# A change to a kernel

A Trainium2 kernel in raw Bass. Each change is traced through the code before it is run; then its result is given, and at the end why.

## The inputs

From the reference program:

~~~python
D_MODEL = 1024
BATCH = 1
SEQ = 256
DEPTH = 1
N_MEM = 256
EPS = 1e-6
GLA_HEADS = 4
GLA_DK = D_MODEL // 16
GLA_DV = D_MODEL // 8
GLA_RANK = 16
GLA_GATE_NORMALIZER = 16.0
GLA_CHUNK = 64
MOBA_HEADS = 4
MOBA_DH = D_MODEL // 16
MOBA_BLOCK = 256
MOBA_TOPK = 3
MOBA_QBLOCK = 128
MEM_HEADS = 4
MEM_DH = D_MODEL // 16
GLA_QK_W = GLA_HEADS * GLA_DK
GLA_V_W = GLA_HEADS * GLA_DV
MOBA_W = MOBA_HEADS * MOBA_DH
MEM_W = MEM_HEADS * MEM_DH
D_MIX = GLA_V_W + MOBA_W + MEM_W
IN_SPLITS = (GLA_QK_W, GLA_QK_W, GLA_V_W, GLA_V_W, GLA_RANK, MOBA_W, MOBA_W, MOBA_W, MEM_W)
D_IN = sum(IN_SPLITS)
N_GROUPS = 4
EXPERTS_PER_GROUP = 8
N_EXPERTS = N_GROUPS * EXPERTS_PER_GROUP
MOE_TOPK = 2
MOE_FF = D_MODEL // 2
MOE_BLOCK = 128
DEPTH_2 = 2
N_MIXERS = 2
N_ATTN_LAYERS = (DEPTH_2 + 1) // 2
N_SSM_LAYERS = DEPTH_2 // 2
HEAD_DIM = 64
N_HEADS = D_MODEL // (2 * HEAD_DIM)
Q_BLOCK = 128
REL_BUCKETS = 32
REL_MAX_DIST = 128
GROUP_CH = 16
GROUPS = D_MODEL // GROUP_CH
SSM_STATE = 64
def setup_inputs(seed=0):
    out = dict(first_inputs(seed))
    for name, value in second_inputs(seed + 1).items():
        if name != "x":
            out[name + "_2"] = value
    return out
def setup_inputs(seed=0):
    import zlib
    import numpy as np
    out = dict(_drawn_inputs(seed))
    spreads = {}
    factors = {'mem_norm_g': 8.0,
     'gla_out_norm_g': 22.44,
     'moba_q_norm_g': 31.181,
     'moba_k_norm_g': 27.407,
     'mem_q_norm_g': 8.0,
     'mem_k_norm_g': 8.0,
     'b_router_group': 51.615,
     'b_router_expert': 24.718,
     'ssm_lam_re_2': 200.0,
     'ssm_c_re_2': 123.528,
     'ssm_c_im_2': 124.536,
     'ssm_b_glu_2': 64.0,
     'b_gla_gk': 3.259,
     'ffn_norm_g': 7.601,
     'attn_subln_g_2': 43.768,
     'ssm_lam_im_2': 33.328,
     'ssm_log_dt_2': 37.248,
     'ssm_b_re_2': 45.736,
     'ssm_b_im_2': 45.584,
     'norm_g_2': 8.0,
     'attn_lam_2': 8.0,
     'rel_bias_2': 5.897,
     'ple_w_gate_2': 3.753}
    for name, (base, spread) in spreads.items():
        noise = np.random.default_rng([zlib.crc32(name.encode()), seed]).standard_normal(out[name].shape)
        drawn = base * np.exp(spread * noise) if base else spread * noise
        out[name] = jnp.asarray(drawn.astype(out[name].dtype))
    for name, factor in factors.items():
        out[name] = (out[name] * factor).astype(out[name].dtype)
    return out
~~~

## The kernel

This version passes the check below. Parts that the changes do not touch are left out, as marked.

~~~python
from contextlib import ExitStack
import math
import numpy as np
import concourse.bass as bass
from concourse import mybir
F32 = mybir.dt.float32
U32 = mybir.dt.uint32
I32 = mybir.dt.int32
F32R = mybir.dt.float32r
ALU = mybir.AluOpType
ACT = mybir.ActivationFunctionType
AX = mybir.AxisListType
T = 256
D = 1024
NSLOT = 7
SCR = 20500
UNIT = 3072
NEXP = 32
CAP = 64
FF_TILES = 22
NEG = -1e30
MAGIC = 12582912.0
TWO_PI = 2.0 * math.pi
SMALL = [
    ("attn_g", 8), ("mem_g", 8), ("ffn_g", 8), ("b_gk", 2), ("gla_g", 1), ("mbq_g", 1), ("mbk_g", 1),
    ("mq_g", 1), ("mk_g", 1), ("norm_g", 128), ("subln_g", 1), ("lam_re", 32), ("lam_im", 32),
    ("log_dt", 32), ("ssm_d", 8), ("b_glu", 16), ("lamv", 256), ("rbias", 36), ("w_r", 288),
    ("w_gk", 256), ("relb", 16),
]
CONST = [
    ("ident", 128), ("anti", 128), ("onesD", 128), ("onesB", 128), ("ones128", 128), ("mask", 128), ("tiew", 8),
    ("eps", 1), ("zero", 1), ("halfpi", 1), ("scanm", 256), ("tvec", 256), ("bucket", 512), ("cut", 512),
    ("before", 128), ("ones", 128),
]
def columns(table):
    at, out = 0, {}
    for name, n in table:
        out[name] = (at, at + n)
        at += n
    return out, at
SCOL, NSC = columns(SMALL)
CCOL, NCC = columns(CONST)
class Eng:
    def __init__(self, name, sem):
        self.name, self.sem, self.n, self.q, self.seen = name, sem, 0, [], {}
    def wait(self, *toks):
        for t in toks:
            if t is None:
                continue
            sem, v = t
            if self.seen.get(id(sem), 0) >= v:
                continue
            self.seen[id(sem)] = v
            self.q.append(lambda e, sem=sem, v=v: e.wait_ge(sem, v))
    def do(self, fn, *toks, inc=True):
        self.wait(*toks)
        if inc:
            self.n += 1
            self.q.append(lambda e: fn(e).then_inc(self.sem, 1))
            return (self.sem, self.n)
        self.q.append(fn)
        return None
    def enter(self, sem):
        self.saved = (self.sem, self.n, self.q, self.seen)
        self.sem, self.n, self.q, self.seen = sem, 0, [], {}
    def leave(self, flag):
        part = self.q
        self.sem, self.n, self.q, self.seen = self.saved
        def body(e):
            v = e.value_load(flag)
            with e.If(v != 0):
                for f in part:
                    f(e)
        self.q.append(body)
    @property
    def last(self):
        return (self.sem, self.n) if self.n else None
def program(nc, A, out, stage):
    with ExitStack() as ctx, ExitStack() as ctx_areas:
        def sb(name, shape, dt=F32):
            return ctx.enter_context(nc.sbuf_tensor(name, shape, dt))
        def sem(name):
            return ctx.enter_context(nc.semaphore(name))
        pe, act, dve, pool = (Eng(n, sem("s_" + n)) for n in ("pe", "act", "dve", "pool"))
        ring = sb("ring", [128, NSLOT, UNIT])
        s_ring = [sem(f"s_ring{i}") for i in range(NSLOT)]
        xT = sb("xT", [128, 8, T])
        hT = sb("hT", [128, 8, T])
        sq = sb("sq", [128, 8, T])
        small = sb("small", [128, NSC])
        cst = sb("cst", [128, NCC])
        rstd = sb("rstd", [128, 2, 2 * T])
        flag = sb("flag", [1, 1], I32)
        area = {"n": 0}
        def part(kind):
            if "ctx" in area:
                area["ctx"].close()
            c = area["ctx"] = ctx_areas.enter_context(ExitStack())
            area["n"] += 1
            n = area["n"]
            get = lambda name, shape, dt: c.enter_context(nc.sbuf_tensor(f"{name}{n}", shape, dt))
            if kind == "scr":
                area["scr"] = get("scr", [128, SCR], F32)
            else:
                for name, shape in (("gu", [128, 2, 2, 2048]), ("dn", [128, 3, 2, 1024]), ("hx", [128, 2, 8, T]),
                                    ("hh", [128, 2, 2, T])):
                    area[name] = get(name, shape, F32R)
        acc = ctx.enter_context(nc.psum_tensor("acc", [128, 4, 512], F32))
        wkt = [ctx.enter_context(nc.psum_tensor(f"wk{i}", [128, 512], F32)) for i in range(4)]
        def sm(name, a=0, b=None):
            s, e = SCOL[name]
            return small[:, s + a:(e if b is None else s + b)]
        def cs(name, a=0, b=None):
            s, e = CCOL[name]
            return cst[:, s + a:(e if b is None else s + b)]
        units = []
        released = {}
        branch = {}
        s_ringb = [sem(f"s_ringb{i}") for i in range(NSLOT)]
        def unit(src, ncols):
            n = len(units)
            units.append((src, ncols))
            if branch.get("on"):
                s = (n + branch["at"]) % NSLOT
                return n, ring[:, s, 0:ncols], (s_ringb[s], 16 * (n // NSLOT + 1))
            s = n % NSLOT
            return n, ring[:, s, 0:ncols], (s_ring[s], 16 * (n // NSLOT + 1))
        def release(n, tok):
            released[n] = tok
        def chunk(src):
            n, w, t = unit(src, 2048)
            return n, w.rearrange("p (k n) -> p k n", k=8), t
        loads = []
        def load(dst, src, *toks):
            s = sem(f"s_ld{len(loads)}")
            loads.append(s)
            act.wait(*toks)
            act.q.append(lambda e: e.dma_start(dst, src).then_inc(s, 16))
            return (s, 16)
        wk_free = [None] * 4
        wk_at = [0]
        wk_n = [4]
        def bank():
            i = wk_at[0] % wk_n[0]
            wk_at[0] += 1
            free = wk_free[i]
            assert free != "busy"
            wk_free[i] = "busy"
            return i, wkt[i], free
        acc_free = [None]
        def mm(out_, lhsT, rhs, start, stop, *toks, inc=False, skip=False):
            return pe.do(lambda e: e.matmul(out_, lhsT, rhs, start=start, stop=stop, skip_group_check=skip),
                         *toks, inc=inc)
        def tr(out_, in_, *toks, inc=False):
            return pe.do(lambda e: e.transpose(out_, in_, cs("ident")), *toks, inc=inc)
        def A_(out_, in_, func, *toks, **kw):
            return act.do(lambda e: e.activation(out_, in_, func, **kw), *toks, act.last)
        def tt(out_, a, b, op, *toks, eng=None):
            g = eng or dve
            return g.do(lambda e: e.tensor_tensor(out_, a, b, op), *toks, g.last)
        def ts(out_, a, s1, s2, op0, op1, *toks, eng=None):
            g = eng or dve
            if s2 is None:
                return g.do(lambda e: e.tensor_scalar(out_, a, s1, None, op0), *toks, g.last)
            return g.do(lambda e: e.tensor_scalar(out_, a, s1, s2, op0, op1), *toks, g.last)
        def stt(out_, a, s, b, op0, op1, *toks):
            return dve.do(lambda e: e.scalar_tensor_tensor(out=out_, in0=a, scalar=s, in1=b, op0=op0, op1=op1),
                          *toks, dve.last)
        def cp(out_, a, *toks):
            return dve.do(lambda e: e.tensor_copy(out_, a), *toks, dve.last)
        def memset(out_, v, *toks, eng=None):
            g = eng or dve
            return g.do(lambda e: e.memset(out_, v), *toks, g.last)
        def recip(out_, a, *toks):
            return dve.do(lambda e: e.reciprocal(out_, a), *toks, dve.last)
        def red(out_, a, op, *toks, negate=False, axis=AX.X):
            return dve.do(lambda e: e.tensor_reduce(out_, a, axis, op, negate=negate), *toks, dve.last)
        def fence(kind=None):
            if kind:
                part(kind)
            last = [g.last for g in (pe, act, dve, pool)]
            for g in (pe, act, dve, pool):
                g.wait(*last)
        MUL, ADD, SUB, MAX, MIN = ALU.mult, ALU.add, ALU.subtract, ALU.max, ALU.min
        t_x = load(xT[:, :, :], A["xT"].rearrange("(k p) t -> p k t", p=128))
        t_cst = load(cst[:, :], A["cst"])
        t_sm = load(small[:, :], A["small"])
        for g in (pe, act, dve, pool):
            g.wait(t_cst, t_sm)
        dve.wait(t_x)
        def bc(ap, n):
            return ap.rearrange("p (o t) -> p o t", o=1).broadcast_to([128, n, ap.shape[-1]])
        rs_free = [None, None]
        rs_at = [0]
        def stat(src, ones, ntile, groups, *toks):
            r = rs_at[0] % 2
            rs_at[0] += 1
            t = A_(sq[:, 0:ntile, :], src, ACT.Square, *toks, pe.last)
            i, b, free = bank()
            n = len(groups)
            for gi, grp in enumerate(groups):
                for k in grp:
                    tok = mm(b[:, gi * T:(gi + 1) * T], ones, sq[:, k, :], k == grp[0], k == grp[-1],
                             t, free, inc=True if k == grp[-1] else False)
            t = A_(rstd[:, r, 0:n * T], b[:, 0:n * T], ACT.Sqrt, tok, rs_free[r], bias=cs("eps"))
            wk_free[i] = t
            t = recip(rstd[:, r, 0:n * T], rstd[:, r, 0:n * T], t)
            return [rstd[:, r, g * T:(g + 1) * T] for g in range(n)], t, r
        def norm_in(dst, src, g, *toks):
            rs, t, r = stat(src[:, :, :], cs("onesD"), 8, [list(range(8))], dve.last, *toks)
            for k in range(8):
                t2 = stt(dst[:, k, :], src[:, k, :], g[:, k:k + 1], rs[0], MUL, MUL, t, pe.last)
            rs_free[r] = t2
            return t2
        def norm_add(src, g, *toks, half=False):
            i, b, free = bank()
            if half:
                ts(g, g, 0.5, None, MUL, None)
            for k in range(8):
                t = A_(sq[:, k, :], src[:, k, :], ACT.Square, *toks, pe.last)
                tok = mm(b[:, 0:T], cs("onesD"), sq[:, k, :], k == 0, k == 7, t, free, inc=(k == 7))
            r = rs_at[0] % 2
            rs_at[0] += 1
            t = A_(rstd[:, r, 0:T], b[:, 0:T], ACT.Sqrt, tok, rs_free[r], bias=cs("eps"))
            wk_free[i] = t
            t = recip(rstd[:, r, 0:T], rstd[:, r, 0:T], t)
            out_ = []
            for k in range(8):
                stt(sq[:, k, :], src[:, k, :], g[:, k:k + 1], rstd[:, r, 0:T], MUL, MUL, tok)
                out_.append(tt(xT[:, k, :], xT[:, k, :], sq[:, k, :], ADD))
            acc_free[0] = dve.last
            rs_free[r] = dve.last
            return out_
        def acc_tile(k):
            return acc[:, k // 2, (k % 2) * T:(k % 2 + 1) * T]
        acc3 = acc[:, :, :].rearrange("p b (h t) -> p (b h) t", t=T)
        def lin_fm(lhs, nk, rhs, ntiles, evac, *toks):
            for i0 in range(0, ntiles, 2):
                n = min(2, ntiles - i0)
                i, b, free = bank()
                for j in range(n):
                    for k in range(nk):
                        tok = mm(b[:, j * T:(j + 1) * T], lhs(k, i0 + j), rhs(k), k == 0, k == nk - 1,
                                 *toks, free, inc=(k == nk - 1 and j == n - 1))
                wk_free[i] = evac(i0, n, b, tok)
        def lin_acc(nk, lhs, rhs, *toks, k0=True, k1=True, tiles=range(8)):
            for k in range(nk):
                for d in tiles:
                    tok = mm(acc_tile(d), lhs(k, d), rhs(k), k0 and k == 0 and d % 2 == 0,
                             k1 and k == nk - 1, *toks, acc_free[0], inc=(k == nk - 1 and d == tiles[-1]), skip=True)
            return tok
        gb_free = {"s": [None] * 3, "h": [None] * 3}
        def glu(src, nunits, rhs, gsil, ghid, scale=None, *toks):
            pend = []
            state = {"last": None}
            def down(f, h, th, un, w, last):
                for d in range(8):
                    off = 2048 + d * 128
                    tok = mm(acc_tile(d), w[:, off:off + 128], h, f == 0 and d % 2 == 0, last,
                             th, acc_free[0], inc=(d == 7), skip=True)
                gb_free["h"][f % 3] = tok
                release(un, tok)
                state["last"] = tok
            for f in range(nunits):
# ... lines 265 to 276 left out
                if scale is not None:
                    row, tr_ = scale(f)
                    t2 = tt(h, h, row, MUL, tr_)
                pend.append((f, h, t2, un, w, f == nunits - 1))
                if len(pend) > 1:
                    down(*pend.pop(0))
            down(*pend.pop(0))
            return state["last"]
        def project(src, x, *toks):
            for c in range(4):
                un, wo, tw = chunk(src[c])
                tok = lin_acc(8, lambda k, d: wo[:, k, (d % 2) * 128:(d % 2 + 1) * 128], lambda k: x[:, k, :],
                              tw, *toks, tiles=range(2 * c, 2 * c + 2))
                release(un, tok)
            return tok
        class Scr:
            def __init__(self):
                self.at = 0
            def get(self, *shape):
                n = int(np.prod(shape))
                ap = area["scr"][:, self.at:self.at + n]
                self.at += n
                assert self.at <= SCR, self.at
                if len(shape) == 2:
                    ap = ap.rearrange("p (a b) -> p a b", a=shape[0])
                elif len(shape) == 3:
                    ap = ap.rearrange("p (a b c) -> p a b c", a=shape[0], b=shape[1])
                return ap
        def softmax_rows(S, st, *toks, src=None):
            src = S if src is None else src
            t = red(st[:, 0, :], src, MAX, *toks, negate=True)
            for q in range(2):
                t = A_(S[:, q, :], src[:, q, :], ACT.Exp, t, bias=st[:, 0, q:q + 1], accum_out=st[:, 1, q:q + 1])
            return recip(st[:, 2, :], st[:, 1, :], t)
        def transpose_p(P, pT, *toks, free_pT=None):
            i, b, free = bank()
            for kt in range(2):
                for q in range(2):
                    t = tr(b[:, kt * T + q * 128:kt * T + (q + 1) * 128], P[:, q, kt * 128:(kt + 1) * 128],
                           *toks, free, inc=(kt == 1 and q == 1))
            t2 = A_(pT, b[:, :].rearrange("p (a b) -> p a b", a=2), ACT.Copy, t, free_pT)
            wk_free[i] = t2
            return t, t2
# ... lines 320 to 381 left out
        def q_evac(i0, n, b, tok):
            for j in range(2):
                for o in range(2):
                    p = slice(64 * o, 64 * o + 64)
                    t = stt(qz[p, 2 * j + o, :], b[p, j * T:(j + 1) * T], 0.125, expP[p, j, :], MUL, MUL, tok, t_n, z0)
            return t
        def k_evac(i0, n, b, tok):
            b3 = b[:, :].rearrange("p (a t) -> p a t", a=2)
            tt(kinv, b3, expN, MUL, tok, t_n)
            return tt(kendT, b3, expE, MUL, t_e)
# ... lines 392 to 452 left out
            def r_evac(i0, n, b, tok):
                return A_(rsil[:, 2 * c:2 * c + 2, :], b[:, :].rearrange("p (a t) -> p a t", a=2), ACT.Silu, tok)
# ... lines 455 to 473 left out
            def ev(i0, n, b, tok):
                b3 = b[:, :].rearrange("p (a t) -> p a t", a=2)
                rs, t, r = stat(b3, cs("onesB"), 2, [[0], [1]], tok)
                for j in range(2):
                    if dst_f is not None:
                        t2 = stt(dst_f[:, j, :], b3[:, j, :], sm(gname), rs[j], MUL, MUL, t)
                    else:
                        for o in range(2):
                            p = slice(64 * o, 64 * o + 64)
                            t2 = stt(dst_z[p, 2 * j + o, :], b3[p, j, :], sm(gname)[p, :], rs[j][p, :], MUL, MUL, t, z)
                rs_free[r] = t2
                return t2
# ... lines 486 to 538 left out
        def finish(src=xT):
            s = sem("s_fin")
            act.wait(dve.last, act.last)
            act.q.append(lambda e: e.dma_start(out.rearrange("(k p) t -> p k t", p=128), src[:, :, :]).then_inc(s, 16))
            act.q.append(lambda e: e.wait_ge(s, 16))
        def emit():
            block = ctx.enter_context(nc.Block())
# ... lines 546 to 564 left out
            def play(g):
                def body(e):
                    for f in g.q:
                        f(e)
                return body
# ... lines 570 to 583 left out
        L = S2.get(2, 36)
        R = S2.get(2, 96)
# ... lines 586 to 599 left out
        def onehot(dst, src, mx, n):
            tt(dst, src, mx.broadcast_to([128, 2, n]), ALU.is_ge)
            tw_ = cs("tiew").rearrange("p (o t) -> p o t", o=1)[:, :, 0:n].broadcast_to([128, 2, n])
            tt(dst, dst, tw_, MUL)
            m = R[:, :, 95:96]
            red(m, dst, MAX)
            return tt(dst, dst, m.broadcast_to([128, 2, n]), ALU.is_equal)
# ... lines 607 to 642 left out
        M = S2.get(2, 32)
# ... lines 644 to 647 left out
        SG = [S2.get(2, 128) for _ in range(2)]
        G = [S2.get(T) for _ in range(2)]
# ... lines 650 to 663 left out
        rank = b[:, 0:64].rearrange("p (a n) -> p a n", a=2)
        ts(late, rank, float(CAP), None, ALU.is_ge, None, tok)
        tt(late, late, comb, MUL)
        red(mx[:, 0:1], b[:, 64:96], MAX)
        t_fl = ts(flag[:, :], mx[0:1, 0:1], float(CAP), None, ALU.is_gt, None)
        ts(posm, rank, 1.0, None, ADD, None)
        wk_free[i] = dve.last
# ... lines 671 to 682 left out
        NP = NEXP // 2
        it64 = cs("tvec", 0, 64).rearrange("p (a b t) -> p a b t", a=1, b=1).broadcast_to([128, 2, 2, 64])
        t_sg, t_G, t_X, t_Yp, t_ysm, f_X, f_Y, f_ysm, f_sg, f_G = {}, {}, {}, {}, {}, {}, {}, {}, {}, {}
        def choose(p):
            x = p % 2
            v = posm[:, :, 2 * p:2 * p + 2].rearrange("p a (b o) -> p a b o", o=1).broadcast_to([128, 2, 2, 64])
            c = comb[:, :, 2 * p:2 * p + 2].rearrange("p a (b o) -> p a b o", o=1).broadcast_to([128, 2, 2, 64])
            tt(Sel[x], v, it64, ALU.is_equal, f_sg.get(p - 2), t_pos)
            if CAP < 64:
                tt(Sel[x][:, :, :, CAP:], Sel[x][:, :, :, CAP:], Sel[x][:, :, :, CAP:], SUB)
            t_sg[p] = tt(SG[x].rearrange("p a (b t) -> p a b t", b=2), Sel[x], c, MUL)
        def gather(p):
# ... lines 695 to 712 left out
        def turn(p):
            x = p % 2
            for hf in range(2):
                i, b, free = bank()
                for k in range(4):
                    tok = tr(b[:, k * 128:(k + 1) * 128], Yp[x][:, 4 * hf + k, :], t_Yp[p], free, inc=(k == 3))
                t = A_(ysm[x][:, hf * 512:(hf + 1) * 512], b[:, :], ACT.Copy, tok, f_ysm.get(p - 2))
                wk_free[i] = t
            t_ysm[p] = t
            f_Y[p] = tok
        def combine(p):
            x = p % 2
            for d in range(8):
                tok = mm(acc_tile(d), ysm[x][:, d * 128:(d + 1) * 128], G[x], p == 0 and d % 2 == 0, p == NP - 1,
                         t_ysm[p], t_G[p], acc_free[0], inc=(d == 7), skip=True)
            f_ysm[p] = f_G[p] = tok
            return tok
# ... lines 730 to 747 left out
        for f in range(4 * NEXP):
# ... lines 749 to 761 left out
            wk_free[i] = s_free[f % 3] = t2
            pend.append((f, un, w, t2))
            if len(pend) > 1:
                moe_down(*pend.pop(0))
# ... lines 766 to 784 left out
        before = [g.last for g in engines]
        for g in engines:
            g.wait(t_fl)
        for g in engines:
            g.enter(sem("s_b" + g.name))
            g.wait(*before)
        wk_free[:] = [None] * 4
# ... lines 792 to 801 left out
        def expert_row(f):
            e_ = f // 4
            if e_ not in row:
                i, b, free = bank()
                tok = mm(b[:, 0:T], sel[0:32, e_, :], combT[0:32, :], True, True, t_cT, free, inc=True)
                t = A_(cb[:, e_ % 2, :], b[:, 0:T], ACT.Copy, tok, cb_free[e_ % 2])
                wk_free[i] = t
                row[e_] = t
            if f % 4 == 3:
                cb_free[e_ % 2] = (dve.sem, dve.n + 1)
            return cb[:, e_ % 2, :], row[e_]
        main_units, main_released = list(units), dict(released)
# ... lines 814 to 832 left out
        def ffn(i, j, xtok):
            fence("ffn")
            GU, DN, HX, HH = (area[n] for n in ("gu", "dn", "hx", "hh"))
            a = (i * 8 + 4 * j) * 8
            g = sm("norm_g", a, a + 8)
            NF = FF_TILES
# ... lines 839 to 842 left out
            def split_gu(f):
                wt[f] = un, w, tw = unit(A["u_ffn"][(2 * i + j) * FF_TILES + f], UNIT)
                hi, lo = GU[:, f % 2, 0, :], GU[:, f % 2, 1, :]
                t = A_(hi, w[:, 0:2048], ACT.Copy, tw, f_gu.get(f - 2))
                t_gu[f] = tt(lo, w[:, 0:2048], hi.bitcast(F32), SUB, t)
            def split_dn(f):
                un, w, tw = wt[f]
                hi, lo = DN[:, f % 3, 0, :], DN[:, f % 3, 1, :]
                t = A_(hi, w[:, 2048:3072], ACT.Copy, tw, f_dn.get(f - 3))
                t_dn[f] = tt(lo, w[:, 2048:3072], hi.bitcast(F32), SUB, t)
                release(un, t_dn[f])
            split_gu(0)
            split_dn(0)
            for k in range(8):
                t = A_(HX[:, 0, k, :], xT[:, k, :], ACT.Copy, xtok[k], scale=g[:, k:k + 1])
                t_hx.append(stt(HX[:, 1, k, :], xT[:, k, :], g[:, k:k + 1], HX[:, 0, k, :].bitcast(F32), MUL, SUB, t))
                t_sq.append(A_(sq[:, k, :], xT[:, k, :], ACT.Square))
            isq, bsq, freesq = bank()
            r = rs_at[0] % 2
            rs_at[0] += 1
            row = rstd[:, r, 0:T]
            THREE = ((0, 0), (0, 1), (1, 0))
            hid_free = [None, None]
            t_hid = {}
            def down(f, last):
                h, hs = HH[:, f % 2], DN[:, f % 3]
                for d in range(8):
                    for n, (x, y) in enumerate(THREE):
                        tok = mm(acc_tile(d), hs[:, x, d * 128:(d + 1) * 128], h[:, y, :],
                                 f == 0 and d % 2 == 0 and n == 0, last and n == 2,
                                 t_hid[f], t_dn[f], acc_free[0], inc=(d == 7 and n == 2), skip=True)
                hid_free[f % 2] = f_dn[f] = tok
                return tok
# ... lines 876 to 908 left out
        def ng(i, g):
            return sm("norm_g", (i * 8 + g) * 8, (i * 8 + g + 1) * 8)
        def ple(i):
            fence("scr")
            S = Scr()
# ... lines 914 to 922 left out
                def ev(i0, n, b, tok):
                    return A_(sg[:, 2 * c4:2 * c4 + 2, :], b[:, :].rearrange("p (a t) -> p a t", a=2), ACT.Sigmoid, tok)
# ... lines 925 to 942 left out
        V = S3.get(2, 1024)
# ... lines 944 to 956 left out
        wk_free[i] = t
        s_rv = sem("s_rv")
        act.wait(t)
        rdram = A["rscratch"]
        act.q.append(lambda e: e.dma_start(rdram, rvec[0:16, :]).then_inc(s_rv, 16))
        lv = sm("lamv").rearrange("p (a b n) -> p a b n", a=2, b=2)
        tt(lamt, lv[:, :, 0, :], lv[:, :, 1, :], MUL)
# ... lines 964 to 972 left out
            def ev(i0, n, b, tok):
                c = base + i0
                b3 = b[:, :].rearrange("p (a t) -> p a t", a=2)
                if c >= 8:
                    return A_(kf[:, c - 8:c - 6, :], b3, ACT.Copy, tok)
                q4 = qz2[:, 2 * c:2 * c + 4, :].rearrange("p (a m) t -> p a m t", m=2)
                A_(q4[0:64, :, 0, :], b3[0:64, :, :], ACT.Copy, tok, z, scale=0.125)
                return A_(q4[64:128, :, 1, :], b3[64:128, :, :], ACT.Copy, tok, scale=0.125)
# ... lines 981 to 993 left out
        for h in range(8):
# ... lines 995 to 997 left out
            for m in range(2):
                src = bass.AP(tensor=rdram.tensor, offset=rdram.offset + (2 * h + m) * 512,
                              ap=[[1, 128], [1, 384]])
                sbt.append(load(bh[:, m, :], src))
            Ss = []
            for m in range(2):
# ... lines 1004 to 1013 left out
                wk_free[i] = act.last
                Ss.append((S, s_))
            (P0, r0), (P1, r1) = Ss
            lmh = lm[h % 2]
# ... lines 1018 to 1070 left out
        def frac(dst, src, tmp):
            ts(tmp, src, MAGIC, None, ADD, None)
            ts(tmp, tmp, MAGIC, None, SUB, None)
            return tt(dst, src, tmp, SUB)
        def sincos(s_out, c_out, f, tmp, *toks):
            A_(s_out, f, ACT.Sin, *toks, scale=TWO_PI * (1 - 1e-7))
            A_(tmp, f, ACT.Abs)
            return A_(c_out, tmp, ACT.Sin, scale=-TWO_PI, bias=cs("halfpi"))
# ... lines 1079 to 1113 left out
        for s in range(32):
# ... lines 1115 to 1127 left out
            P, Q = pr[x2], ww[x2]
# ... lines 1129 to 1138 left out
            M = md[x2]
# ... lines 1140 to 1162 left out
            def ev_gate(i0, n, b, tok):
                for j in range(2):
                    c = 2 * u + j
                    t = A_(zs[:, j, :], b[:, j * T:(j + 1) * T], ACT.Sigmoid, tok, dve.last, bias=sm("b_glu", 8 + c, 9 + c))
                return t
            def ev_val(i0, n, b, tok):
                for j in range(2):
                    c = 2 * u + j
                    t = stt(zz[:, c, :], b[:, j * T:(j + 1) * T], sm("b_glu", c, c + 1), zs[:, j, :], ADD, MUL, tok, act.last)
                return t
# ... lines 1173 to 1190 left out
def _ktile(w, cols=None):
    K, N = w.shape
    return np.ascontiguousarray(w.reshape(K // 128, 128, N).transpose(1, 0, 2).reshape(128, -1))
def _glu_units(wg, wu, wd):
    n, _, F = wg.shape
    f = F // 128
    out = np.empty((n, f, 128, UNIT), wg.dtype)
    for a, w in enumerate((wg, wu)):
        out[..., a * 1024:(a + 1) * 1024] = w.reshape(n, 8, 128, f, 128).transpose(0, 3, 2, 1, 4).reshape(n, f, 128, 1024)
    out[..., 2048:] = wd.reshape(n, f, 128, 1024)
    return out.reshape(n * f, 128, UNIT)
def _chunks(w):
    return np.stack([_ktile(w[:, c:c + 256]) for c in range(0, w.shape[1], 256)])
def _feat(v):
    return v.reshape(-1, 8, 128).transpose(2, 0, 1).reshape(128, -1)
def _constants():
    c = np.zeros((128, NCC), np.float32)
    def put(name, v):
        a, b = CCOL[name]
        c[:, a:b] = v
# ... lines 1211 to 1262 left out
    def put(name, v):
        x, y = SCOL[name]
        s[0:v.shape[0], x:y] = v
# ... lines 1266 to 1274 left out
    def states(v):
        return v.reshape(32, 128).T
# ... lines 1277 to 1302 left out
STAGE = 9
def kernel(**inputs):
# ... lines 1305 to 1311 left out
    for name, a in lay.items():
        arrays[f"in_{name}"] = a
        A[name] = nc.dram_tensor(f"in_{name}", a.shape, _mybir.dt.from_np(a.dtype), kind="ExternalInput").ap()
# ... lines 1315 to 1319 left out
    A["rscratch"] = nc.dram_tensor("rscratch", (16, 512), F32, kind="Internal").ap()
    out = nc.dram_tensor("out_0", (D, T), F32, kind="ExternalOutput").ap()
# ... lines 1322 to 1326 left out
~~~

## The check

Each version is built for the chip and then run in the instruction-level simulator with its race detector on. The run must end, and the outputs must be finite and agree with the reference within bounds. A version can fail by a data race, a semaphore race, a deadlock, NaN or inf, wrong values, a read of memory that it has not written, or a refusal by the build. The simulator fills memory that was never written with NaN and refuses most reads of bytes that still belong to an earlier tile.

## Change 1, to the kernel above

~~~diff
--- before.py
+++ after.py
@@ -16,7 +16,7 @@
 SCR = 20500
 UNIT = 3072
 NEXP = 32
-CAP = 64
+CAP = 12
 FF_TILES = 22
 NEG = -1e30
 MAGIC = 12582912.0
@@ -56,7 +56,7 @@
         self.wait(*toks)
         if inc:
             self.n += 1
-            self.q.append(lambda e: fn(e).then_inc(self.sem, 1))
+            self.q.append(lambda e, sem=self.sem: fn(e).then_inc(sem, 1))
             return (self.sem, self.n)
         self.q.append(fn)
         return None
~~~

### Trace

1. Hunk 1 sets `CAP` from 64 to 12. It is used in `late`, in the threshold for `flag`, and in the guarded `if CAP < 64` line on `Sel[x]`. Hunk 2 binds the semaphore as a default, `sem=self.sem`, in the queued lambda of `Eng.do`. This touches the increment of every counted instruction on pe, act, dve and pool.

2. Does `CAP` size any buffer? In the printed lines the slot width is a literal 64: `it64 = cs("tvec", 0, 64)`, `S2.get(2, 128)` for SG (two experts of 64), and the views `[128, 2, 2, 64]`. No printed allocation or matmul width follows `CAP`, so no shape shrinks. The body of `gather` is left out.

3. The new instruction is `tt(Sel[x][:, :, :, CAP:], ..., SUB)`. The slice is [128, 2, 2, 52], with partitions in dim 0. Output and both inputs are the same SBUF range on VectorE, all starting in the same quadrant, so the operands are legal. The compare just before it writes all 64 columns, so the bytes are written, and they are 0 or 1: x - x = 0, with no NaN.
   `tt` appends `g.last`, so the subtraction waits for the compare and the following multiply waits for the subtraction. The Trainium skill says a same-engine read-after-write on VectorE needs a semaphore; this chain has one. `t_sg[p]` comes from the multiply, so it covers the subtraction too. WAR on `Sel[x]` against pair p-2 is still held by `f_sg.get(p - 2)` on the compare.

4. Do the fast path and the late path divide the assignments consistently? `late` is rank >= 12, times `comb`. Ranks 0..11 make 12 kept slots, and columns 12..63 are cleared. An expert with 13 tokens has rank 12 late, and `flag` tests count > 12, so the flag is raised exactly when something is late. The pairing of `posm` = rank + 1 with `tvec` depends on `_constants` and lines 671 to 682, which are left out.

5. Is the branch now taken? 256 tokens with `MOE_TOPK` 2 give at least 512 assignments over 32 experts, a mean of 16. Some expert has at least 16 > 12, so `flag` is 1. At 64 the branch may never have been entered, so its body may now run for the first time.

6. What did the old lambda do in a branch? `enter` sets `self.sem` to `s_b...` with n = 0, and tokens returned are `(s_b, n)`. `leave` restores `self.sem` before any queued function is played. The old `then_inc(self.sem, 1)` looked the name up at play time, so it would have incremented the main semaphore while waits in the branch watched `s_b`: a hang.

7. The new lambda takes `sem` when `do` is called. In the branch, the first increment goes to `s_b` and its token is `(s_b, 1)`; the second gives 2, and so on. For main instructions the bound object equals the restored one, so counts there do not change. `e.wait_ge(sem, v)` already bound its semaphore. Step 6's hang is closed by this line.

8. Entry order: every engine in `engines` runs `g.wait(t_fl)` in main and loads `flag` in `body`. Inside, `seen` is empty and `g.wait(*before)` waits for all main work, so resetting `wk_free[:] = [None] * 4` is covered.

9. `cb_free[e_ % 2] = (dve.sem, dve.n + 1)` predicts a token. `glu` calls `scale(f)` and next issues `tt(h, h, row, MUL, tr_)`. `expert_row` issues only PE and ACT work, so that multiply is number n+1. Expert 2's copy into `cb[:, 0, :]` therefore waits for f = 3's multiply.

10. Ring in the branch: `unit` returns `s_ringb[s]` with 16 * (n // 7 + 1). Units 0 to 6 wait 16 and unit 7 waits 32 on the slot of unit 0. Slots are distinct within a round because `at` is a constant shift. The loader is in `emit`, left out.

11. Would the branch lose the fast result? `glu` starts banks with `f == 0 and d % 2 == 0`, clearing the written bits, so the fast sum must be saved or replaced around it. The saved state and the exit join lie in lines 766 to 784 and 814 to 832, left out; no printed line shows a loss.

12. Nothing printed fails. The riskiest new access is the branch's traffic on its own semaphores, closed by `sem=self.sem`; the remaining risk lies in the unprinted join and sum after the branch. The forecast is that the version passes.

Verdict before the run: it passes the check (chance of passing: 75 in 100).

### Result

The version passed the check.

## Why change 1 passed

A near version deadlocked:

~~~text
DeadlockException: Deadlock detected!
simulate(): machine quiescent with 42 timeline(s) still parked — deadlock:
  core 0 I-17603: parked on SemWait { wait: SyncWait { sync_type: semaphore, id: 123, ant_name: Some("s_bpe"), wait_mode: sem_ge_imm, wait_value: Some(1), wait_reg: None }, receive_overhead_ns: 7 }
  core 0 I-22642: parked on SemWait { wait: SyncWait { sync_type: semaphore, id: 123, ant_name: Some("s_bpe"), wait_mode: sem_ge_imm, wait_value: Some(2), wait_reg: None }, receive_overhead_ns: 8 }
[cut]
~~~

From that version to this one:

~~~diff
--- before.py
+++ after.py
@@ -57,5 +57,5 @@
         if inc:
             self.n += 1
-            self.q.append(lambda e: fn(e).then_inc(self.sem, 1))
+            self.q.append(lambda e, sem=self.sem: fn(e).then_inc(sem, 1))
             return (self.sem, self.n)
         self.q.append(fn)
~~~

The easiest break was in the branch's semaphores. `enter(sem("s_b" + g.name))` swaps `self.sem`, and `do` returns tokens `(self.sem, self.n)` on that new semaphore. `leave` then restores `self.sem` while the program is still being recorded; the queued functions run later, in `play`. A lambda that looks up `self.sem` at that later time increments the main semaphore, while the branch's waits, bound by `sem=sem` in `wait`, watch `s_bpe` and its siblings. The line `lambda e, sem=self.sem: fn(e).then_inc(sem, 1)` fixes the semaphore when the instruction is recorded, so increment and token agree.

The near version differs in that one line only. Its message shows I-17603 parked on `s_bpe` for value 1 and I-22642 on the same semaphore for value 2: not even the first increment arrived. The waits were reached, so the branch was entered. With `CAP = 12` that is forced: 256 tokens times `MOE_TOPK` 2 is 512 over 32 experts, a mean of 16, so some count exceeds 12 and `flag` is 1.

The deciding rule is from the code and Python's late lookup of attributes; the message confirms it. A chip run of the near version: not run, but a semaphore nobody increments would hang there too.

The trace in hindsight. The forecast was right. Steps 6 and 7 decided it: late lookup of `self.sem` sends branch increments to the main semaphore, and the bound default cures it. The near run's waits on `s_bpe` for 1 and 2 confirm step 6.

Step 5's count holds: 512 / 32 = 16 > 12. Step 3's slice of 52 columns and step 10's 16 and 32 hold. Step 11 says "no printed line shows a loss" and leaves the join open, as do steps 2 and 4 for `gather` and `posm`; these rested on left-out lines. The pass settles, for the simulator and these inputs, that the branch ends and the result agrees.

To carry over. When instructions are recorded as closures and replayed later, check for each attribute the closure reads whether it is swapped and restored in between; when a changed threshold opens a guarded branch, trace that its increments and waits name the same semaphore.
